# A change to a kernel

A Trainium2 kernel in raw Bass. Each change is traced through the code before it is run; then its result is given, and at the end why.

## The inputs

From the reference program:

~~~python
D_MODEL = 1024
BATCH = 1
SEQ = 256
DEPTH = 2
D_FF = ((8 * D_MODEL // 3 + 127) // 128) * 128
FFN_HALF = 0.5
N_SUB = 3
ML_HEADS = 4
ML_QK = D_MODEL // 2
ML_V = D_MODEL
ML_DK = ML_QK // ML_HEADS
ML_DV = ML_V // ML_HEADS
ML_CHUNK = 64
ML_IN = 2 * ML_QK + 2 * ML_V + 2 * ML_HEADS
MB_EXPAND = 2
MB_DI = MB_EXPAND * D_MODEL
MB_HEADDIM = 64
MB_HEADS = MB_DI // MB_HEADDIM
MB_GROUPS = 4
MB_HPG = MB_HEADS // MB_GROUPS
MB_STATE = 128
MB_CONV = 4
MB_CHUNK = 128
MB_CONV_DIM = MB_DI + 2 * MB_GROUPS * MB_STATE
MB_IN = 2 * MB_DI + 2 * MB_GROUPS * MB_STATE + MB_HEADS
N_MLSTM_LAYERS = (DEPTH + 1) // 2
N_MAMBA_LAYERS = DEPTH // 2
EPS = 1e-6
DEPTH_2 = 1
N_HEADS = 8
HEAD_DIM = 128
ATTN_WIDTH = N_HEADS * HEAD_DIM
CONV_WIDTH = 1024
CONV_K = 3
MOBA_BLOCK = 256
MOBA_TOPK = 3
Q_CHUNK = 8
N_BUCKETS = 32
MAX_DISTANCE = 128
IN_COLS = sum(IN_WIDTHS)
IN_OFFSETS = tuple(int(o) for o in np.cumsum(IN_WIDTHS)[:-1])
_drawn_inputs = setup_inputs
def setup_inputs(seed=0):
    out = dict(first_inputs(seed))
    for name, value in second_inputs(seed + 1).items():
        if name != "x":
            out[name + "_2"] = value
    return out
def setup_inputs(seed=0):
    import zlib
    import numpy as np
    out = dict(_drawn_inputs(seed))
    spreads = {}
    factors = {'mb_conv_b': 8.0, 'mb_D': 2.84, 'norm_g_2': 4.108, 'rel_bias_2': 14.412}
    for name, (base, spread) in spreads.items():
        noise = np.random.default_rng([zlib.crc32(name.encode()), seed]).standard_normal(out[name].shape)
        drawn = base * np.exp(spread * noise) if base else spread * noise
        out[name] = __import__('jax').numpy.asarray(drawn.astype(out[name].dtype))
    for name, factor in factors.items():
        out[name] = (out[name] * factor).astype(out[name].dtype)
    return out
~~~

## The kernel

This version passes the check below. Parts that the changes do not touch are left out, as marked.

~~~python
import numpy as np
from contextlib import ExitStack
import concourse.bass as bass
from concourse import mybir
F32 = mybir.dt.float32
F32R = mybir.dt.float32r
BF16 = mybir.dt.bfloat16
ALU = mybir.AluOpType
ACT = mybir.ActivationFunctionType
AX = mybir.AxisListType.X
P = 128
D = 1024
SEQ = 256
T = SEQ // P
KT = D // P
F = 2816
FB = 256
NF = F // FB
UNIT = 2048
SLOTS = 3
EPS = 1e-6
NEG = -1e30
H_ML, DK, DV = 4, 128, 256
# ... lines 24 to 27 left out
STAGES = 7
ROW_MOD = 0
ROW_C = ROW_MOD + 7 * 24
ROW_MBW = ROW_C + 16
# ... lines 32 to 38 stand in the diff
    def on(self, ins, k=1):
# ... lines 40 to 44 left out
    def enter(self, i, per):
        self.i, self.per, self.first = i, per, self.n
    def leave(self, steps):
        assert self.n - self.first == self.per, (self.n - self.first, self.per)
        self.n, self.i = self.first + self.per * steps, None
class Uses:
    def __init__(self, n):
        self.n, self.i, self.steps = [0] * n, None, 0
# ... lines 53 to 56 left out
    def enter(self, i, steps):
        self.i, self.steps = i, steps
    def leave(self):
        self.i = None
def build(nc, x_in, units, ada_units, rows, bcast, mlw, mlb, mbw, mbv, mbd, nw_ml, nw_mb, rel, onehot,
# ... lines 62 to 64 left out
    with ctx:
        def sb(name, shape, dt=F32):
# ... lines 67 to 72 left out
        xhi = sb("xhi", [P, 16, SEQ], F32R)
        xlo = sb("xlo", [P, 16, SEQ], F32R)
        hf = sb("hf", [P, KT, SEQ])
        x = sb("x", [P, T, D])
        gp = sb("gp", [P, 2, D])
# ... lines 78 to 83 left out
        ones = sb("ones", [P, SEQ])
        zero = sb("zero", [1, 512], BF16)
        negh = sb("negh", [P, 8])
        ssx = sb("ssx", [P, 8, 8])
# ... lines 88 to 91 left out
        ps = ctx.enter_context(nc.psum_tensor("ps", [P, 8, 512], F32))
        def m(off, *shape):
            n = int(np.prod(shape))
            assert off + n <= WORDS, off + n
            ap = M[:, off:off + n]
            return ap.rearrange("p (a b) -> p a b", b=shape[1]) if len(shape) == 2 else ap
        acc = m(0, 6144)
        araw = m(6144, 2, UNIT)
        brow = m(10240, 2, D)
        sil = m(12288, T, FB)
        g = m(12800, T, FB)
# ... lines 103 to 109 stand in the diff
        sm = m(13072, 8, 8)
# ... lines 111 to 127 left out
        hfl = hf[:, :, :].rearrange("p a b -> p (a b)")
# ... lines 129 to 141 left out
        oneh_sb = m(17024, REL)
# ... lines 143 to 148 stand in the diff
        w_hi = [sem(f"w_hi{s}") for s in range(SLOTS)]
        w_lo = [sem(f"w_lo{s}") for s in range(SLOTS)]
# ... lines 151 to 157 stand in the diff
            gt_ps gt_hi gt_lo
            ml_gate ml_na ml_e ml_u ml_l ml_rows ml_em ml_ct ml_cols ml_sc ml_nm ml_arg ml_E ml_ST ml_nd
# ... lines 160 to 164 left out
        S = {k: sem(k) for k in names}
        y_done = [sem(f"y_done{t}") for t in range(T)]
        x_new = [sem(f"x_new{t}") for t in range(T)]
        s1_ok = [sem(f"s1_ok{t}") for t in range(T)]
        sil_ok = [sem(f"sil_ok{t}") for t in range(T)]
        g_ok = [sem(f"g_ok{t}") for t in range(T)]
        pj_ok = [sem(f"pj_ok{b}") for b in range(2)]
        pj_free = [sem(f"pj_free{b}") for b in range(2)]
        KIND = ["ffn", "ml", "ffn", "ffn", "mb", "ffn", "hy"][:STAGES]
        FFN_NO = {0: 0, 2: 1, 3: 2, 5: 3}
# ... lines 175 to 177 left out
        ONE = 1
        LAST, used = {}, [0] * SLOTS
        for n_, kind_ in enumerate(KIND):
# ... lines 181 to 183 left out
            else:
                if kind_ == "hy":
                    used_before_hy = list(used)
                blocks, outs = {"ml": (6, 4), "mb": (10, 8), "hy": (20, 12)}[kind_]
# ... lines 188 to 193 left out
        def wait_y(eng, n, t):
            if t == 0:
# ... lines 196 to 211 stand in the diff
            us = Uses(SLOTS)
            aunit = [0]
            ua = Uses(2)
            def load(s, index):
                n = us.next(s)
                if us.i is not None or n > 0:
# ... lines 218 to 229 stand in the diff
                sp.dma_start(brow[:, :, :], bass.AP(bcast.tensor, k * 2 * D, [[0, P], [1, 2 * D]]))\
                  .then_inc(S["brow_in"], 16)
            sp.dma_start(vrow[:, :, :], rows.rearrange("(a p) n -> p a n", p=P)).then_inc(S["rows_in"], 16)
# ... lines 233 to 236 left out
            sp.dma_start(negr_sb[0:H_AT, :], negrow[:, :]).then_inc(S["bias_in"], 16)
            sp.dma_start(rel_sb[0:32, :], rel[:, :]).then_inc(S["bias_in"], 16)
            for a in range(2, 8):
# ... lines 240 to 249 stand in the diff
            sp.dma_start(mlw_sb[:, :, :], mlw).then_inc(S["mlc_in"], 16)
            sp.dma_start(mlb_sb[0:4, :], mlb[0:4, :]).then_inc(S["mlc_in"], 16)
            sp.dma_start(mlb_sb[32:36, :], mlb[4:8, :]).then_inc(S["mlc_in"], 16)
            sp.dma_start(mbw_sb[:, :, :], mbw).then_inc(S["mbc_in"], 16)
            sp.dma_start(mbv_sb[:, :], mbv).then_inc(S["mbc_in"], 16)
            sp.dma_start(mbd_sb[:, :], bass.AP(mbd.tensor, 0, [[0, P], [1, H_MB]])).then_inc(S["mbc_in"], 16)
# ... lines 256 to 289 stand in the diff
                        sp.wait_ge(S["tr_ok"], 2 * n + 2)
                        sp.dma_start(nwm, bass.AP(nw_mb.tensor, 0, [[0, P], [1, DI]])).then_inc(S["nwm_in"], 16)
                    if kind == "hy":
                        for t in range(T):
                            sp.wait_ge(x_new[t], n)
                        sp.wait_ge(S["scratch_out"], 16)
                        sp.dma_start(bmr[:, :, 0:P], bass.AP(scratch.tensor, 0, [[1, P], [REL, H_AT], [1, P]]))\
# ... lines 297 to 311 stand in the diff
                        unit[0] += 2
# ... lines 313 to 329 left out
        def _(pool):
# ... lines 331 to 345 left out
            def inv_rms(src, dst, count, ready):
# ... lines 347 to 350 left out
                pool.wait_ge(ready, taken[ready.name])
            for n, kind in enumerate(KIND):
# ... lines 353 to 362 stand in the diff
                    pool.tensor_tensor(og[:, 0, :], og[:, 0, :], nwl, ALU.mult).then_inc(S["ml_gw"], 1)
# ... lines 364 to 391 left out
        def _(act):
# ... lines 393 to 396 left out
            def hi(s):
                n = us.next(s)
                act.wait_ge(w_in[s], 16 * n + 16)
                if us.i is not None or n > 0:
                    act.wait_ge(w_used[s], n + CREDIT[s])
                act.activation(whi[:, s, :], raw[:, s, :], ACT.Copy).then_inc(w_hi[s], 1)
            def project(blocks, evacs, pb):
                with act.Fori(0, blocks) as i:
                    us.enter(i, blocks)
                    hi(0)
                    act.wait_ge(pj_ok[0], i + (pb + 1))
                    evacs(0, i)
                    n1 = i + us.n[1]
                    hi(1)
                    evacs(1, i)
                    us.leave()
# ... lines 413 to 422 left out
            def out_units(outs, more):
                for u in range(2, outs):
                    hi(u % SLOTS)
                if more:
                    hi(0)
# ... lines 428 to 435 stand in the diff
                        act.wait_ge(S["x_in"], 16)
                    else:
                        act.wait_ge(x_new[t], n)
                    act.activation(hfl[:, t * D:(t + 1) * D], x[:, t, :], ACT.Square,
                                   accum_out=ssx[:, n, t:t + 1]).then_inc(S["pre_ss"], 1)
                for half in range(2):
# ... lines 442 to 447 stand in the diff
                        if not (isinstance(done, int) and done == 0):
                            act.wait_ge(g_ok[t], done)
# ... lines 450 to 466 left out
                    act.wait_ge(w_used[2], us.n[2] + CREDIT[2])
                    act.wait_ge(S["gt_ps"], NF * f + NF)
# ... lines 469 to 475 stand in the diff
# ... lines 476 to 499 left out
                    act.wait_ge(S["ml_r"], 1)
                    for t in range(T):
                        for h in range(H_ML):
                            act.activation(hfl[:, (4 * t + h) * DV:(4 * t + h + 1) * DV],
                                           ps[:, 2 * t + h // 2, (h % 2) * DV:(h % 2 + 1) * DV], ACT.Square,
                                           scale=sm[:, 2, 4 * t + h:4 * t + h + 1],
                                           accum_out=sm[:, 3, 4 * t + h:4 * t + h + 1]).then_inc(S["ml_ss"], 1)
                    for q in range(2):
                        act.wait_ge(S["ml_tr"], q + 1)
                        act.activation(xhi[:, 4 * q:4 * q + 4, :], ps[:, 4 + 2 * q:6 + 2 * q, :], ACT.Copy)\
# ... lines 510 to 516 stand in the diff
# ... lines 517 to 576 left out
                if kind == "hy":
# ... lines 578 to 631 left out
                    for t in range(T):
                        act.wait_ge(S["hy_fx"], t + 1)
                        act.activation(hfl[:, t * D:(t + 1) * D], x[:, t, :], ACT.Square,
                                       accum_out=ssx[:, n, 4 + t:5 + t]).then_inc(S["hy_fs"], 1)
                else:
                    for t in range(T):
                        wait_y(act, n, t)
                        act.activation(hfl[:, t * D:(t + 1) * D], ps[:, 2 * t:2 * t + 2, :], ACT.Square,
                                       accum_out=ssx[:, n, 4 + t:5 + t]).then_inc(S["post_ss"], 1)
        @block.tensor
        def _(pe):
            us = Uses(SLOTS)
            pe.sem_inc(w_used[2], CREDIT[2])
            def mm(out, lhsT, rhs, start=False, stop=False):
                return pe.matmul(out, lhsT, rhs, start=start, stop=stop, skip_group_check=True)
# ... lines 647 to 650 left out
            def ready(s):
                pe.wait_ge(w_lo[s], us.next(s) + (1 + CREDIT[s]))
            def by_token(s, t, last):
                for kk in range(4):
                    k = 4 * s + kk
                    w = slice(kk * 512, kk * 512 + 512)
                    r = three(ps[:, 4 + t, :], xhi[:, k, t * P:(t + 1) * P], xlo[:, k, t * P:(t + 1) * P],
                              whi[:, s, w], wlo[:, s, w], start=(k == 0), stop=(k == 7))
                return r
# ... lines 660 to 711 left out
            def down(s, k, start=False, stop=False, done0=None):
                ready(s)
                for t in range(T):
                    for kk in range(2):
                        for n in range(2):
                            w = slice(kk * D + n * 512, kk * D + n * 512 + 512)
                            r = three(ps[:, 2 * t + n, :], xhi[:, k + kk, t * P:(t + 1) * P],
                                      xlo[:, k + kk, t * P:(t + 1) * P], whi[:, s, w], wlo[:, s, w],
                                      start=start and kk == 0, stop=stop and kk == 1)
# ... lines 721 to 738 stand in the diff
            pe.wait_ge(S["rows_in"], 16)
# ... lines 740 to 742 left out
# ... lines 743 to 749 stand in the diff
                for k in range(KT):
                    for t in range(T):
                        r = pe.transpose(ps[:, k // 2, (k % 2) * SEQ + t * P:(k % 2) * SEQ + (t + 1) * P],
# ... lines 753 to 760 stand in the diff
                            pe.wait_ge(S["hy_bm"], k - 1)
# ... lines 762 to 768 stand in the diff
                    b = NF * f
                    def turn(i):
                        for t in range(T):
                            pe.wait_ge(g_ok[t], i + (b + 1))
                        pe.wait_ge(S["gt_lo"], i + (b + ONE))
                        for kk in range(2):
                            for t in range(T):
                                r = pe.transpose(ps[:, 6, kk * SEQ + t * P:kk * SEQ + (t + 1) * P],
                                                 g[:, t, kk * P:(kk + 1) * P], ident[:, :])
                        r.then_inc(S["gt_ps"], 1)
# ... lines 779 to 782 left out
                    pe.wait_ge(S["pre_lo"], 2 * n + 2)
                    by_token(1, 0, True).then_inc(s1_ok[0], 1)
# ... lines 785 to 815 stand in the diff
                    pb = PROJ_BEFORE[n]
                    project(2, False, pb)
# ... lines 818 to 858 left out
                    for k in range(KT):
# ... lines 860 to 862 left out
                        if k % 4 == 3:
                            r.then_inc(S["ml_tr"], 1)
# ... lines 865 to 874 stand in the diff
                    pb = PROJ_BEFORE[n]
                    project(6, False, pb)
# ... lines 877 to 995 left out
        def _(dve):
            c = Count(S["acc_dve"])
            us = Uses(SLOTS)
            ua = Uses(2)
# ... lines 1000 to 1006 left out
            def lo(s):
                n = us.next(s)
# ... lines 1009 to 1022 stand in the diff
                        step(r)
                r.then_inc(a_used[s], 1)
# ... lines 1025 to 1030 stand in the diff
                        body(0, i)
                    lo(1)
                    if body:
# ... lines 1034 to 1039 stand in the diff
            def out_units(outs, more):
                for u in range(2, outs):
                    lo(u % SLOTS)
                if more:
                    lo(0)
                    lo(1)
            def mod_columns(k):
                r = ROW_MOD + 24 * k
                dve.wait_ge(S["mod_cols"], k + 1)
                mark(dve.tensor_tensor(shT[:, k, :], ps[:, 7, 0:8], cols[:, r:r + 8], ALU.add))
                step(dve.tensor_tensor(modc[:, :], ps[:, 7, 8:16], cols[:, r + 8:r + 16], ALU.add))
                dve.scalar_tensor_tensor(out=g1T[:, k, :], in0=modc[:, :], scalar=1.0, in1=cols[:, r + 16:r + 24],
# ... lines 1052 to 1064 stand in the diff
            def log1p(e, u, ln, z, u_ok, ln_ok):
                dve.tensor_scalar(u, e, 1.0, None, ALU.add).then_inc(u_ok, 1)
# ... lines 1067 to 1077 left out
            dve.wait_ge(S["wd_ps"], 1)
# ... lines 1079 to 1101 stand in the diff
                    for k in range(4 * half, 4 * half + 4):
                        r = dve.tensor_scalar(hf[:, k, :], ps[:, k // 2, (k % 2) * SEQ:(k % 2 + 1) * SEQ],
                                              g1T[:, n, k:k + 1], shT[:, n, k:k + 1], ALU.mult, ALU.add)
                    r.then_inc(S["pre_hf"], 1)
                for half in range(2):
                    dve.wait_ge(S["pre_hi"], 2 * n + half + 1)
# ... lines 1108 to 1162 stand in the diff
                    dve.wait_ge(S["mlc_in"], 64)
                    step(dve.tensor_scalar(G(1), ps[32:36, 7, 0:SEQ], mlb_sb[32:36, :], None, ALU.add))
# ... lines 1165 to 1171 left out
                    step(dve.tensor_tensor(G(8), G(0), G(7), ALU.subtract))
                    step(dve.tensor_tensor_scan(G(4), G(8), G(8), 0.0, ALU.max, ALU.max))
# ... lines 1174 to 1184 stand in the diff
                        e, q = E_ml[:, h, :], ps[:, h, 0:SEQ]
# ... lines 1186 to 1193 left out
                    for h in range(H_ML):
# ... lines 1195 to 1198 left out
                        if h:
# ... lines 1200 to 1205 stand in the diff
                                                  op0=ALU.mult, op1=ALU.max))
# ... lines 1207 to 1221 left out
                    for q in range(2):
                        dve.wait_ge(S["ml_hi"], q + 1)
# ... lines 1224 to 1230 stand in the diff
                    dve.wait_ge(S["mbc_in"], 48)
# ... lines 1232 to 1333 left out
                if kind == "hy":
# ... lines 1335 to 1420 left out
                    yb = vh
# ... lines 1422 to 1427 left out
                    for t in range(T):
                        dve.wait_ge(S["hy_fr"], t + 1)
# ... lines 1430 to 1442 stand in the diff
# ... lines 1443 to 1450 left out
    for j, (kind, _, rest) in enumerate(stages):
# ... lines 1452 to 1471 left out
        ffn = [_ffn_units(a["ffn_w1"][layer, s], a["ffn_w3"][layer, s], a["ffn_w2"][layer, s]) for s in range(2)]
# ... lines 1473 to 1484 left out
    def ada(w, n):
        return w.reshape(4, 2, P, 3 * n, D).transpose(3, 0, 2, 1, 4).reshape(-1, P, UNIT)
    ada_units = np.concatenate([ada(a["ada_w"][0], 3), ada(a["ada_w"][1], 3), ada(a["w_ada_2"][0], 1)])
# ... lines 1488 to 1495 left out
    bcast = np.stack([adab[:, 2], post], 1).reshape(1, -1)
# ... lines 1497 to 1506 left out
        x_in=a["x"].reshape(SEQ, D), units=units, ada_units=ada_units, rows=rows, bcast=bcast, mlw=mlw,
# ... lines 1508 to 1512 left out
    args = [nc.dram_tensor(k, v.shape, mybir.dt.from_np(v.dtype), kind="ExternalInput").ap() for k, v in arrays.items()]
# ... lines 1514 to 1517 left out
~~~

## The check

Each version is built for the chip and then run in the instruction-level simulator with its race detector on. The run must end, and the outputs must be finite and agree with the reference within bounds. A version can fail by a data race, a semaphore race, a deadlock, NaN or inf, wrong values, a read of memory that it has not written, or a refusal by the build. The simulator fills memory that was never written with NaN and refuses most reads of bytes that still belong to an earlier tile.

## Change 1, to the kernel above

~~~diff
--- before.py
+++ after.py
@@ -32,7 +32,8 @@
 ROW_HYW = ROW_MBW + 5 * CONV_F
 ROWS = 384
 assert ROW_HYW + 24 <= ROWS
-ADA_GROUPS = {0: (1, 2), 2: (3,), 3: (4, 5), 5: (6,)}
+ADA_PLAN = {0: (8, 2, 4), 2: (36, 0, 2), 3: (48, 4, NF - 1), 5: (72, 0, 2)}
+ADA_ML = 24
 class Count:
     def __init__(self, sem):
         self.sem, self.n, self.i, self.per = sem, 0, None, 0
@@ -103,7 +104,10 @@
         qkT = m(0, 8, SEQ)
         vv = m(2048, T, D)
         og = m(4096, T, D)
-        am = m(6144, T, D)
+        am = m(0, T, D)
+        acc2 = m(6144, 3072)
+        araw2 = [t_[:, 8:16, :].rearrange("p a b -> p (a b)") for t_ in (xhi, xlo)]
+        brow2 = m(16000, 2, D)
         E_ml = m(9216, H_ML, 384)
         gt = m(10752, 9, SEQ)
         colm = m(13056, T, 8)
@@ -143,6 +147,8 @@
         negr_sb = m(17408, REL)
         vrow = m(14712, 3, P)
         jrev = m(8192, P)
+        def yb_of(n):
+            return m(2048, T, D) if n == 1 else m(16000, T, D)
         def xn_of(n):
             return m(6144, T, D) if n == 6 else m(16000, T, D)
         w_in = [sem(f"w_in{s}") for s in range(SLOTS)]
@@ -151,7 +157,7 @@
         w_used = [sem(f"w_used{s}") for s in range(SLOTS)]
         a_in = [sem(f"a_in{s}") for s in range(2)]
         a_used = [sem(f"a_used{s}") for s in range(2)]
-        names = """x_in rows_in bias_in mlc_in mbc_in nwm_in scratch_in scratch_out bmr_in out_in brow_in
+        names = """x_in rows_in bias_in mlc_in mbc_in nwm_in scratch_in scratch_out bmr_in out_in brow_in brow2_in zero_acc2
             const zero_acc cols_tr cols_ok c_ok wd_ps wd_ok  acc_act acc_dve acc_pool
             post_ss post_rstd pre_ss pre_rstd xn_ok tr_ok pre_hf pre_hi pre_lo
             mod_cols mod_gate mods_ok gate_read gp_ok
@@ -196,16 +202,19 @@
                 eng.wait_ge(y_done[0], n + 1)
             else:
                 eng.wait_ge(w_used[LAST[n][0]], LAST[n][1])
-        MODS_BEFORE = {n_: 1 + sum(len(v) for k, v in ADA_GROUPS.items() if k < n_) for n_ in range(7)}
-        ADA_PEEL = {1: 2, 2: 4}
-        A_TOTAL = {}
-        at = [6, 6]
-        A_TOTAL[0] = tuple(at)
-        for n_ in (0, 2, 3, 5):
-            k = len(ADA_GROUPS[n_])
-            at = [at[0] + (12 if k == 2 else 11), at[1] + (12 if k == 2 else 1)]
-            for gr in ADA_GROUPS[n_]:
-                A_TOTAL[gr] = tuple(at)
+        GATES_BEFORE = [0, 2, 3, 4, 6, 6, 7]
+        def ada_steps(n):
+            two = ADA_PLAN[n][2]
+            return [(f_, k_, p_) for f_, k_, p_ in ((0, two, 2), (two, NF - 1 - two, 1)) if k_]
+        A_TOTAL = {"start": (4, 4)}
+        at = [4, 4]
+        for n_ in (0, 1, 2, 3, 5):
+            if n_ == 1:
+                at = [at[0] + 8, at[1] + 4]
+            else:
+                _, before_, two = ADA_PLAN[n_]
+                at = [at[0] + before_ // 2 + NF - 1, at[1] + before_ // 2 + two]
+            A_TOTAL[n_] = tuple(at)
         @block.sync
         def _(sp):
             unit = [0]
@@ -218,12 +227,14 @@
                     sp.wait_ge(w_lo[s], n + CREDIT[s])
                 sp.dma_start(raw[:, s, :], units[bass.ds(index, 1), :, :].rearrange("u p n -> p (u n)"))\
                   .then_inc(w_in[s], 16)
-            def load_ada(s, index):
+            def load_ada(s, index, place=(araw[:, 0, :], araw[:, 1, :])):
                 n = ua.next(s)
                 if ua.i is not None or n > 0:
                     sp.wait_ge(a_used[s], n)
-                sp.dma_start(araw[:, s, :], ada_units[bass.ds(index, 1), :, :].rearrange("u p n -> p (u n)"))\
-                  .then_inc(a_in[s], 16)
+                unit_ = ada_units[bass.ds(index, 1), :, :].rearrange("u p n -> p (u n)")
+                if place is araw2:
+                    unit_ = unit_.bitcast(F32R)
+                sp.dma_start(place[s], unit_).then_inc(a_in[s], 16)
             def load_brow(k):
                 if k:
                     sp.wait_ge(S["gp_ok"], k)
@@ -240,10 +251,9 @@
                 load_ada(a % 2, a)
             load(0, 0)
             load(1, 1)
-            for a in range(8, 12):
+            for a in range(8, 10):
                 load_ada(a % 2, a)
-            load_brow(0)
-            unit[0], aunit[0] = 2, 12
+            unit[0], aunit[0] = 2, 10
             sp.wait_ge(S["wd_ok"], 1)
             sp.wait_ge(S["cols_ok"], 1)
             sp.dma_start(nwl, bass.AP(nw_ml.tensor, 0, [[0, P], [1, D]])).then_inc(S["mlc_in"], 16)
@@ -256,34 +266,37 @@
             sp.dma_start(scratch[:, :], wdist[0:H_AT, :]).then_inc(S["scratch_out"], 16)
             for n, kind in enumerate(KIND):
                 if kind == "ffn":
-                    na = len(ADA_GROUPS[n])
-                    if n:
+                    if KIND[n - 1] != "ffn" and n:
                         for t in range(T):
                             sp.wait_ge(x_new[t], n)
-                    load_brow(MODS_BEFORE[n])
+                    if n == 2:
+                        sp.wait_ge(S["mod_gate"], 3)
                     load(0, unit[0])
                     load(1, unit[0] + 1)
-                    for a in range(ADA_PEEL[na]):
-                        load_ada(a % 2, aunit[0] + a)
+                    load_brow(GATES_BEFORE[n])
                     unit[0] += 2
-                    aunit[0] += ADA_PEEL[na]
-                    with sp.Fori(0, NF - 1) as i:
-                        us.enter(i, NF - 1)
-                        ua.enter(i, NF - 1)
-                        load(2, i * 3 + unit[0])
-                        load_ada(0, i * na + aunit[0])
-                        load(0, i * 3 + (unit[0] + 1))
-                        load(1, i * 3 + (unit[0] + 2))
-                        if na == 2:
-                            load_ada(1, i * na + (aunit[0] + 1))
-                        us.leave()
-                        ua.leave()
-                    unit[0] += 3 * (NF - 1)
-                    aunit[0] += na * (NF - 1)
+                    if n:
+                        for a in range(ADA_PLAN[n][1]):
+                            load_ada(a % 2, aunit[0])
+                            aunit[0] += 1
+                    for _, steps, per in ada_steps(n):
+                        with sp.Fori(0, steps) as i:
+                            us.enter(i, steps)
+                            ua.enter(i, steps)
+                            load(2, i * 3 + unit[0])
+                            load_ada(0, i * per + aunit[0])
+                            load(0, i * 3 + (unit[0] + 1))
+                            load(1, i * 3 + (unit[0] + 2))
+                            if per == 2:
+                                load_ada(1, i * per + (aunit[0] + 1))
+                            us.leave()
+                            ua.leave()
+                        unit[0] += 3 * steps
+                        aunit[0] += per * steps
                     load(2, unit[0])
                     unit[0] += 1
-                    if na == 2:
-                        load_brow(MODS_BEFORE[n] + 1)
+                    if n in (0, 3):
+                        load_brow(GATES_BEFORE[n] + 1)
                 else:
                     blocks, outs = {"ml": (6, 4), "mb": (10, 8), "hy": (20, 12)}[kind]
                     if kind == "mb":
@@ -297,15 +310,31 @@
                           .then_inc(S["bmr_in"], 16)
                         sp.dma_start(bmr[:, :, P:SEQ], bass.AP(scratch.tensor, P, [[1, P], [REL, H_AT], [1, P]]))\
                           .then_inc(S["bmr_in"], 16)
-                    with sp.Fori(0, blocks) as i:
-                        us.enter(i, blocks)
-                        load(0, i * 2 + unit[0])
-                        load(1, i * 2 + (unit[0] + 1))
-                        us.leave()
-                    unit[0] += 2 * blocks
+                    if kind == "ml":
+                        sp.wait_ge(S["tr_ok"], 2 * n + 2)
+                        sp.dma_start(brow2[:, :, :], bass.AP(bcast.tensor, 2 * 2 * D, [[0, P], [1, 2 * D]]))\
+                          .then_inc(S["brow2_in"], 16)
+                    for steps, per in ((4, 1), (2, 2)) if kind == "ml" else ((blocks, 0),):
+                        with sp.Fori(0, steps) as i:
+                            us.enter(i, steps)
+                            ua.enter(i, steps)
+                            load(0, i * 2 + unit[0])
+                            if per:
+                                load_ada(0, i * per + aunit[0], araw2)
+                            load(1, i * 2 + (unit[0] + 1))
+                            if per == 2:
+                                load_ada(1, i * per + (aunit[0] + 1), araw2)
+                            us.leave()
+                            ua.leave()
+                        unit[0] += 2 * steps
+                        aunit[0] += per * steps
                     for u in range(2, outs):
                         load(u % SLOTS, unit[0])
                         unit[0] += 1
+                        if kind == "ml":
+                            for s in range(2):
+                                load_ada(s, aunit[0], araw2)
+                                aunit[0] += 1
                     if kind != "hy":
                         load(0, unit[0])
                         load(1, unit[0] + 1)
@@ -353,10 +382,13 @@
                 for t in range(T):
                     pool.wait_ge(S["pre_ss"], 2 * n + t + 1)
                     inv_rms(ssx[:, n, t:t + 1], ssx[:, n, 2 + t:3 + t], D, S["pre_rstd"])
-                if kind == "ffn":
-                    k = MODS_BEFORE[n]
-                    pool.wait_ge(S["mod_gate"], k)
-                    pool.memset(acc, 0.0).then_inc(S["zero_acc"], 1)
+                if n in (2, 3, 5):
+                    pool.wait_ge(S["mod_gate"], GATES_BEFORE[n])
+                    pool.memset({2: acc, 3: acc[:, 3 * D:6 * D], 5: acc[:, 0:3 * D]}[n], 0.0).then_inc(S["zero_acc"], 1)
+                if n == 1:
+                    for s in range(2):
+                        pool.wait_ge(a_used[s], A_TOTAL[0][s])
+                    pool.memset(acc2, 0.0).then_inc(S["zero_acc2"], 1)
                 if kind == "ml":
                     pool.wait_ge(S["mlc_in"], 64)
                     pool.wait_ge(S["ml_og"], 1)
@@ -428,8 +460,6 @@
                     hi(1)
             act.wait_ge(S["cols_ok"], 1)
             act.activation(cT[:, :], cols[:, ROW_C:ROW_C + 16], ACT.Silu).then_inc(S["c_ok"], 1)
-            hi(0)
-            hi(1)
             for n, kind in enumerate(KIND):
                 for t in range(T):
                     if n == 0:
@@ -442,6 +472,9 @@
                     act.wait_ge(S["pre_hf"], 2 * n + half + 1)
                     act.activation(xhi[:, 4 * half:4 * half + 4, :], hf[:, 4 * half:4 * half + 4, :], ACT.Copy)\
                        .then_inc(S["pre_hi"], 1)
+                if n == 0:
+                    hi(0)
+                    hi(1)
                 if kind == "ffn":
                     f = FFN_NO[n]
                     def silu(t, done):
@@ -469,7 +502,7 @@
                     act.activation(xhi[:, 8:10, :], ps[:, 6, :], ACT.Copy).then_inc(S["gt_hi"], 1)
                     hi(2)
                 if kind == "ml":
-                    act.wait_ge(S["gp_ok"], MODS_BEFORE[n])
+                    act.wait_ge(S["gp_ok"], GATES_BEFORE[n])
                     act.wait_ge(S["ml_na"], 1)
                     act.activation(gt[0:4, 3, :], gt[0:4, 2, :], ACT.Exp).then_inc(S["ml_e"], 1)
                     act.wait_ge(S["ml_u"], 1)
@@ -510,7 +543,7 @@
                            .then_inc(S["ml_hi"], 1)
                     out_units(4, True)
                 if kind == "mb":
-                    act.wait_ge(S["gp_ok"], MODS_BEFORE[n])
+                    act.wait_ge(S["gp_ok"], GATES_BEFORE[n])
                     act.wait_ge(S["mb_na"], 1)
                     act.activation(dtt[0:H_MB, 2, :], dtt[0:H_MB, 1, :], ACT.Exp).then_inc(S["mb_e"], 1)
                     act.wait_ge(S["mbc_in"], 48)
@@ -721,18 +754,23 @@
                     if t == 0 and done0 is not None:
                         r.then_inc(done0, 1)
                 r.then_inc(w_used[s], 1)
-            def modulation(k, a):
+            def mod_sums(k):
+                return acc2 if k == 2 else acc[:, 3 * D * (k % 2):3 * D * (k % 2) + 3 * D]
+            def shift_scale(k, when):
                 for s in range(2):
-                    pe.wait_ge(a_used[s], A_TOTAL[k][s])
+                    pe.wait_ge(a_used[s], A_TOTAL[when][s])
                 if k:
                     pe.wait_ge(S["mods_ok"], k)
                 for q in range(16):
-                    r = mm(ps[:, 7, q:q + 1], acc[:, a + q * P:a + (q + 1) * P], ones[:, 0:1], start=True, stop=True)
+                    r = mm(ps[:, 7, q:q + 1], mod_sums(k)[:, q * P:(q + 1) * P], ones[:, 0:1], start=True, stop=True)
                 r.then_inc(S["mod_cols"], 1)
+            def gate(k, when):
+                for s in range(2):
+                    pe.wait_ge(a_used[s], A_TOTAL[when][s])
                 if k:
                     pe.wait_ge(S["gate_read"], k)
                 for q in range(2):
-                    r = mm(ps[:, 4 + q, :], ones[:, 0:P], acc[:, a + 2 * D + q * 512:a + 2 * D + (q + 1) * 512],
+                    r = mm(ps[:, 4 + q, :], ones[:, 0:P], mod_sums(k)[:, 2 * D + q * 512:2 * D + (q + 1) * 512],
                            start=True, stop=True)
                 r.then_inc(S["mod_gate"], 1)
             pe.wait_ge(S["const"], 5)
@@ -743,7 +781,6 @@
             pe.wait_ge(S["bias_in"], 48)
             mm(ps[0:H_AT, 5, 0:REL], rel_sb[0:32, :], oneh_sb[0:32, :], start=True, stop=True).then_inc(S["wd_ps"], 1)
             pe.wait_ge(S["wd_ok"], 1)
-            modulation(0, 0)
             for n, kind in enumerate(KIND):
                 pe.wait_ge(S["xn_ok"], 2 * n + 2)
                 xn = xn_of(n)
@@ -753,8 +790,10 @@
                                          xn[:, t, k * P:(k + 1) * P], ident[:, :])
                     if k % 4 == 3:
                         r.then_inc(S["tr_ok"], 1)
+                if n == 0:
+                    shift_scale(0, "start")
                 if kind == "hy":
-                    pe.wait_ge(S["gate_read"], MODS_BEFORE[n])
+                    pe.wait_ge(S["gate_read"], GATES_BEFORE[n])
                     pe.wait_ge(S["hy_gs"], 1)
                     for k in range(4):
                         if k >= 2:
@@ -762,7 +801,8 @@
                         mm(ps[:, 4 + k % 2, :], jrev, bmr[:, 2 * k:2 * k + 2, :], start=True, stop=True)\
                             .then_inc(S["hy_flip"], 1)
                     pe.wait_ge(S["hy_bm"], 4)
-                pe.wait_ge(S["gate_read"], MODS_BEFORE[n])
+                if n:
+                    pe.wait_ge(S["gate_read"], GATES_BEFORE[n])
                 pe.wait_ge(S["pre_lo"], 2 * n + 1)
                 if kind == "ffn":
                     f = FFN_NO[n]
@@ -785,31 +825,40 @@
                     by_token(1, 1, True).then_inc(w_used[1], 1)
                     for q in range(4):
                         mm(ps[:, q, :], zero[0:1, 0:P], zero[0:1, :], start=True)
-                    with pe.Fori(0, NF - 1) as i:
-                        us.enter(i, NF - 1)
-                        ready(0)
-                        for t in range(T):
-                            pe.wait_ge(g_ok[t], i + (b + 1))
-                            r = by_token(0, t, False)
-                        r.then_inc(w_used[0], 1)
-                        turn(i)
-                        ready(1)
-                        by_token(1, 0, True).then_inc(s1_ok[0], 1)
-                        by_token(1, 1, True).then_inc(w_used[1], 1)
-                        pe.wait_ge(S["gt_lo"], i + (b + 1 + ONE))
-                        down(2, 8)
-                        us.leave()
+                    for first, steps, _ in ada_steps(n):
+                        with pe.Fori(0, steps) as i:
+                            us.enter(i, steps)
+                            ready(0)
+                            for t in range(T):
+                                pe.wait_ge(g_ok[t], i + (b + first + 1))
+                                r = by_token(0, t, False)
+                            r.then_inc(w_used[0], 1)
+                            turn(i + first)
+                            ready(1)
+                            by_token(1, 0, True).then_inc(s1_ok[0], 1)
+                            by_token(1, 1, True).then_inc(w_used[1], 1)
+                            pe.wait_ge(S["gt_lo"], i + (b + first + 1 + ONE))
+                            down(2, 8)
+                            us.leave()
                     turn(NF - 1)
-                    for q, k in enumerate(ADA_GROUPS[n][:1]):
-                        modulation(k, 0)
+                    if n == 0:
+                        gate(0, 0)
+                        shift_scale(1, 0)
+                    else:
+                        k = {2: 3, 3: 4, 5: 6}[n]
+                        shift_scale(k, n)
+                        gate(k, n)
                     pe.wait_ge(S["gt_lo"], b + NF + ONE)
                     down(2, 8, stop=True, done0=y_done[0])
-                    for k in ADA_GROUPS[n][1:]:
-                        modulation(k, 3 * D)
+                    if n == 0:
+                        gate(1, 0)
+                    if n == 3:
+                        shift_scale(5, n)
+                        gate(5, n)
                 if kind == "ml":
                     pe.wait_ge(S["mlc_in"], 64)
                     pe.wait_ge(S["pre_lo"], 2 * n + 2)
-                    pe.wait_ge(S["mods_ok"], MODS_BEFORE[n])
+                    pe.wait_ge(S["mods_ok"], GATES_BEFORE[n])
                     for k in range(KT):
                         r = mm(ps[0:36, 7, 0:SEQ], mlw_sb[:, k, :], hf[:, k, :], start=(k == 0), stop=(k == 7))
                     r.then_inc(S["ml_gate"], 1)
@@ -865,10 +914,12 @@
                     for u in range(4):
                         pe.wait_ge(S["ml_lo"], u // 2 + 1)
                         down(u % SLOTS, 2 * u, start=(u == 0), stop=(u == 3), done0=y_done[0] if u == 3 else None)
+                    shift_scale(2, 1)
+                    gate(2, 1)
                 if kind == "mb":
                     pe.wait_ge(S["mbc_in"], 48)
                     pe.wait_ge(S["pre_lo"], 2 * n + 2)
-                    pe.wait_ge(S["mods_ok"], MODS_BEFORE[n])
+                    pe.wait_ge(S["mods_ok"], GATES_BEFORE[n])
                     for k in range(KT):
                         r = mm(ps[0:H_MB, 7, 0:SEQ], mbw_sb[:, k, :], hf[:, k, :], start=(k == 0), stop=(k == 7))
                     r.then_inc(S["mb_gate"], 1)
@@ -1009,14 +1060,14 @@
                 dve.wait_ge(w_hi[s], n + 1)
                 dve.tensor_tensor(wlo[:, s, :], raw[:, s, :], whi[:, s, :].bitcast(F32), ALU.subtract)\
                    .then_inc(w_lo[s], 1)
-            def ada(s, a, k0, after):
+            def ada(s, a, k0, after, total=acc, place=(araw[:, 0, :], araw[:, 1, :])):
                 n = ua.next(s)
                 dve.wait_ge(a_in[s], 16 * n + 16)
                 if after is not None:
                     dve.wait_ge(a_used[after[0]], after[1])
-                sums = acc[:, bass.ds((a // 4) * D, D)]
+                sums = total[:, bass.ds((a // 4) * D, D)]
                 for kk in range(2):
-                    r = dve.scalar_tensor_tensor(out=sums, in0=araw[:, s, kk * D:(kk + 1) * D],
+                    r = dve.scalar_tensor_tensor(out=sums, in0=place[s][:, kk * D:(kk + 1) * D].bitcast(F32),
                                                  scalar=cT[:, bass.ds((a % 4) * 2 + (k0 + kk), 1)], in1=sums,
                                                  op0=ALU.mult, op1=ALU.add)
                     if kk == 0:
@@ -1025,6 +1076,7 @@
             def project(blocks, body=None, per=0):
                 with dve.Fori(0, blocks) as i:
                     us.enter(i, blocks)
+                    ua.enter(i, blocks)
                     c.enter(i, per)
                     lo(0)
                     if body:
@@ -1034,6 +1086,7 @@
                         body(1, i)
                     c.leave(blocks)
                     us.leave()
+                    ua.leave()
             def after_piece(p):
                 if p % 4 in (1, 3):
                     lo((0, 1)[p % 4 == 3])
@@ -1052,13 +1105,17 @@
                                          op0=ALU.add, op1=ALU.mult).then_inc(S["mods_ok"], 1)
             def mod_gate(k):
                 dve.wait_ge(S["mod_gate"], k + 1)
-                dve.wait_ge(S["brow_in"], 16 * k + 16)
-                dve.tensor_tensor(gp[:, k % 2, :], ps[:, 4:6, :].rearrange("p a b -> p (a b)"), brow[:, 0, :], ALU.add)\
+                bw = brow2 if k == 2 else brow
+                if k == 2:
+                    dve.wait_ge(S["brow2_in"], 16)
+                else:
+                    dve.wait_ge(S["brow_in"], 16 * (k + 1 - (k > 2)))
+                dve.tensor_tensor(gp[:, k % 2, :], ps[:, 4:6, :].rearrange("p a b -> p (a b)"), bw[:, 0, :], ALU.add)\
                    .then_inc(S["gate_read"], 1)
                 dve.wait_ge(S["gate_read"], k + 1)
                 if k < 6:
                     dve.scalar_tensor_tensor(out=gp[:, k % 2, :], in0=gp[:, k % 2, :],
-                                             scalar=1.0 if k in (1, 4) else 0.5, in1=brow[:, 1, :],
+                                             scalar=1.0 if k in (1, 4) else 0.5, in1=bw[:, 1, :],
                                              op0=ALU.mult, op1=ALU.mult).then_inc(S["gp_ok"], 1)
                 else:
                     dve.tensor_copy(gp[:, k % 2, 0:1], gp[:, k % 2, 0:1]).then_inc(S["gp_ok"], 1)
@@ -1079,23 +1136,31 @@
             dve.tensor_tensor(wdist[0:H_AT, :], ps[0:H_AT, 5, 0:REL], negr_sb[0:H_AT, :], ALU.add).then_inc(S["wd_ok"], 1)
             dve.wait_ge(S["c_ok"], 1)
             dve.wait_ge(S["zero_acc"], 1)
-            last = None
-            for a in range(12):
-                ada(a % 2, a, 0, last)
-                last = (a % 2, ua.n[a % 2])
-                if a == 7:
-                    lo(0)
-                    lo(1)
-            mod_columns(0)
-            mod_gate(0)
-            for n, kind in enumerate(KIND):
-                xn = xn_of(n)
+            last = [None]
+            def ada_one(s, *args, **kw):
+                ada(s, *args[:2], last[0], *args[2:], **kw)
+                last[0] = (s, ua.n[s])
+            def normed_x(n):
                 if n == 0:
                     dve.wait_ge(S["x_in"], 16)
+                if n == 2:
+                    dve.wait_ge(S["gp_ok"], 3)
                 for t in range(T):
                     dve.wait_ge(S["pre_rstd"], 2 * n + t + 1)
-                    dve.tensor_scalar(xn[:, t, :], x[:, t, :], ssx[:, n, 2 + t:3 + t], None, ALU.mult)\
+                    dve.tensor_scalar(xn_of(n)[:, t, :], x[:, t, :], ssx[:, n, 2 + t:3 + t], None, ALU.mult)\
                        .then_inc(S["xn_ok"], 1)
+            ada_one(0, 0, 0)
+            normed_x(0)
+            for a in range(1, 8):
+                ada_one(a % 2, a, 0)
+            mod_columns(0)
+            for n, kind in enumerate(KIND):
+                if n == 3:
+                    ada_one(0, 0, 0)
+                if n:
+                    normed_x(n)
+                if n == 3:
+                    ada_one(1, 1, 0)
                 dve.wait_ge(S["mods_ok"], n + 1)
                 for half in range(2):
                     dve.wait_ge(S["tr_ok"], 2 * n + half + 1)
@@ -1108,55 +1173,67 @@
                     s_ = slice(4 * half, 4 * half + 4)
                     dve.tensor_tensor(xlo[:, s_, :], hf[:, s_, :], xhi[:, s_, :].bitcast(F32), ALU.subtract)\
                        .then_inc(S["pre_lo"], 1)
-                if n in (1, 4):
-                    mod_columns(n + 1)
-                    mod_gate(n + 1)
+                if n == 0:
+                    lo(0)
+                    lo(1)
+                if n == 1:
+                    mod_gate(1)
+                if n == 4:
+                    mod_columns(5)
+                    mod_gate(5)
                 if kind == "ffn":
                     f = FFN_NO[n]
                     b = NF * f
-                    na = len(ADA_GROUPS[n])
-                    k0 = 8 if ADA_GROUPS[n] == (6,) else 0
+                    k0 = 8 if n == 5 else 0
+                    a_next = {0: 8, 2: 12, 3: 2, 5: 0}[n]
                     def gate_up(t, i):
                         dve.wait_ge(sil_ok[t], i + 1)
                         if t == 0 and not (isinstance(i, int) and i == 0):
                             dve.wait_ge(S["gt_ps"], i)
                         dve.tensor_tensor(g[:, t, :], sil[:, t, :], ps[:, 4 + t, FB:2 * FB], ALU.mult)\
                            .then_inc(g_ok[t], 1)
+                    if ADA_PLAN[n][1]:
+                        for a in range(2):
+                            ada_one(a, a_next, k0)
+                            a_next += 1
                     lo(0)
                     gate_up(0, b)
                     lo(1)
                     gate_up(1, b)
-                    dve.wait_ge(S["zero_acc"], f + 2)
-                    last = None
-                    for a in range(ADA_PEEL[na]):
-                        ada(a % 2, a, k0, last)
-                        last = (a % 2, ua.n[a % 2])
-                    dve.wait_ge(a_used[last[0]], last[1])
-                    with dve.Fori(0, NF - 1) as i:
-                        us.enter(i, NF - 1)
-                        ua.enter(i, NF - 1)
-                        c.enter(i, na)
-                        lo(2)
-                        before = (1, i + ua.n[1]) if na == 2 else (0, i + ua.n[0])
-                        ada(0, i * na + ADA_PEEL[na], k0, before)
-                        dve.wait_ge(S["gt_hi"], i + (b + 1))
-                        dve.tensor_tensor(xlo[:, 8:10, :], ps[:, 6, :].rearrange("p (a b) -> p a b", b=SEQ),
-                                          xhi[:, 8:10, :].bitcast(F32), ALU.subtract).then_inc(S["gt_lo"], 1)
-                        lo(0)
-                        gate_up(0, i + (b + 1))
-                        gate_up(1, i + (b + 1))
-                        lo(1)
-                        if na == 2:
-                            ada(1, i * na + (ADA_PEEL[na] + 1), k0, (0, i + (ua.n[0] - (NF - 1) + 1)))
-                        c.leave(NF - 1)
-                        ua.leave()
-                        us.leave()
+                    if n:
+                        dve.wait_ge(S["zero_acc"], FFN_NO[n] + 1)
+                    for first, steps, per in ada_steps(n):
+                        dve.wait_ge(a_used[last[0][0]], last[0][1])
+                        with dve.Fori(0, steps) as i:
+                            us.enter(i, steps)
+                            ua.enter(i, steps)
+                            c.enter(i, per)
+                            lo(2)
+                            ada(0, i * per + a_next, k0, (per - 1, i + ua.n[per - 1]))
+                            dve.wait_ge(S["gt_hi"], i + (b + first + 1))
+                            dve.tensor_tensor(xlo[:, 8:10, :], ps[:, 6, :].rearrange("p (a b) -> p a b", b=SEQ),
+                                              xhi[:, 8:10, :].bitcast(F32), ALU.subtract).then_inc(S["gt_lo"], 1)
+                            lo(0)
+                            gate_up(0, i + (b + first + 1))
+                            gate_up(1, i + (b + first + 1))
+                            lo(1)
+                            if per == 2:
+                                ada(1, i * per + (a_next + 1), k0, (0, i + (ua.n[0] - steps + 1)))
+                            c.leave(steps)
+                            ua.leave()
+                            us.leave()
+                        a_next += per * steps
+                        last[0] = (per - 1, ua.n[per - 1])
                     dve.wait_ge(S["gt_hi"], b + NF)
                     dve.tensor_tensor(xlo[:, 8:10, :], ps[:, 6, :].rearrange("p (a b) -> p a b", b=SEQ),
                                       xhi[:, 8:10, :].bitcast(F32), ALU.subtract).then_inc(S["gt_lo"], 1)
                     lo(2)
-                    mod_columns(ADA_GROUPS[n][0])
-                    mod_gate(ADA_GROUPS[n][0])
+                    if n == 0:
+                        mod_gate(0)
+                        mod_columns(1)
+                    else:
+                        mod_columns({2: 3, 3: 4, 5: 6}[n])
+                        mod_gate({2: 3, 3: 4, 5: 6}[n])
                 if kind == "ml":
                     G = lambda j: gt[0:4, j, :]
                     dve.wait_ge(S["ml_gate"], 1)
@@ -1174,11 +1251,19 @@
                     dve.tensor_tensor(G(2), G(4), G(7), ALU.add).then_inc(S["ml_rows"], 1)
                     dve.wait_ge(S["ml_em"], 1)
                     dve.tensor_scalar(G(2), G(4), -1.0, None, ALU.mult).then_inc(S["ml_rows"], 1)
-                    project(2)
+                    def ada_ml(b, i):
+                        if b == 0:
+                            ada(0, i + ml_a[0], 0, (0, i + ua.n[0]), acc2, araw2)
+                    ml_a = [0]
+                    dve.wait_ge(S["zero_acc2"], 1)
+                    dve.wait_ge(a_used[last[0][0]], last[0][1])
+                    project(2, ada_ml, 1)
+                    ml_a[0] = 2
                     dve.wait_ge(S["ml_ct"], 1)
                     dve.tensor_copy(colm[:, :, :], ps[:, 7, 256:272].rearrange("p (a b) -> p a b", b=8))\
                        .then_inc(S["ml_cols"], 1)
-                    project(2)
+                    project(2, ada_ml, 1)
+                    last[0] = (0, ua.n[0])
                     dve.wait_ge(S["ml_cols"], 1)
                     def exponent(h):
                         dve.wait_ge(S["ml_nm"], h + 1)
@@ -1200,6 +1285,7 @@
                             after_piece(2 * h - 1)
                         dve.wait_ge(S["ml_nd"], h + 1)
                         dve.tensor_copy(sm[:, 0, h:8:4], ps[:, 6 + h % 2, 384:386]).then_inc(S["ml_den"], 1)
+                        ada_one(h % 2, 4 + h, 0, total=acc2, place=araw2)
                     after_piece(7)
                     dve.wait_ge(S["ml_den"], H_ML)
                     step(dve.scalar_tensor_tensor(out=sm[:, 1, :], in0=sm[:, 0, :], scalar=-1.0, in1=sm[:, 0, :],
@@ -1224,7 +1310,9 @@
                         dve.tensor_tensor(xlo[:, 4 * q:4 * q + 4, :], ps[:, 4 + 2 * q:6 + 2 * q, :].rearrange(
                             "p a (c b) -> p (a c) b", b=SEQ), xhi[:, 4 * q:4 * q + 4, :].bitcast(F32), ALU.subtract)\
                            .then_inc(S["ml_lo"], 1)
-                    out_units(4, True)
+                    for u in (2, 3, 4, 5):
+                        lo((2, 0, 0, 1)[u - 2])
+                        ada_one(u % 2, 6 + u, 0, total=acc2, place=araw2)
                 if kind == "mb":
                     R = lambda j: dtt[0:H_MB, j, :]
                     dve.wait_ge(S["mb_gate"], 1)
@@ -1430,13 +1518,16 @@
                         dve.scalar_tensor_tensor(out=yb[:, t, :], in0=x[:, t, :], scalar=ssx[:, n, 6 + t:7 + t],
                                                  in1=gp[:, 1, :], op0=ALU.mult, op1=ALU.mult).then_inc(S["hy_out"], 1)
                 else:
-                    yb = m(16000, T, D)
+                    yb = yb_of(n)
                     for t in range(T):
                         dve.wait_ge(S["post_rstd"], 2 * n + t + 1)
                         step(dve.scalar_tensor_tensor(out=yb[:, t, :], in0=ps[:, 2 * t:2 * t + 2, :]
                                                       .rearrange("p a b -> p (a b)"), scalar=ssx[:, n, 6 + t:7 + t],
                                                       in1=gp[:, n % 2, :], op0=ALU.mult, op1=ALU.mult))
                         dve.tensor_tensor(x[:, t, :], x[:, t, :], yb[:, t, :], ALU.add).then_inc(x_new[t], 1)
+                    if n == 1:
+                        mod_columns(2)
+                        mod_gate(2)
 def _halves(w):
     k, n = w.shape
     return w.reshape(2, 4, P, n // 512, 512).transpose(3, 0, 2, 1, 4).reshape(-1, P, UNIT)
~~~

### Trace

1. Hunks in order.
- Tables: `ADA_PLAN`, `ADA_ML`.
- `am` moves to `m(0)`. New: `acc2` = 6144..9216, `araw2` = `xhi`/`xlo` blocks 8..15, `brow2` = 16000..18048, `yb_of(1)` = 2048..4096. New semaphores `brow2_in`, `zero_acc2`.
- `GATES_BEFORE`, `ada_steps`, `A_TOTAL`.
- SP: fewer early ada loads, split loops, ada loads in the ml stage, `x_new` wait only after a non-ffn stage.
- Pool: partial memsets, and `acc2` zeroed at n=1.
- ACT: first `hi(0)`, `hi(1)` moved; waits renumbered.
- PE: `modulation` split into `shift_scale` (bank 7) and `gate` (banks 4, 5).
- DVE: matching ada placement, `mod_gate`, `yb_of`.

2. Do the unit counts agree? Start: units 0..7, plus 8 and 9 prefetched, so `aunit` is 10. Stage 0 has steps (4 by 2) and (6 by 1): 10..17 and 18..23. ml: 4 + 2·2 + 2·2 = 12, giving 24..35. n=2: 2·2 + 8 = 12. n=3: 4 + 10·2 = 24. n=5: 12. The total is 84, the size of `ada_units` (36+36+12). They agree.

3. Do slots agree with `A_TOTAL`? Start (4,4). Stage 0: (4+1+10, 4+1+4) = (15,9). ml on DVE: two `project(2, ada_ml, 1)` give four on slot 0; `ada_one(h % 2, 4 + h)` gives 2+2; `ada_one(u % 2, 6 + u)` gives 2+2; so (23,13). SP loads in the same slot order. Then (33,15), (45,27), (55,29). No wait asks for more than arrives.

4. Do the sums land where PE reads? `(a // 4) * D`: stage 0 has a=8..23, finishing group 0 in acc[0:3072] and filling group 1 above it. n=2 starts at 12, so group 3 is in the upper half, as k%2=1 gives. n=3 runs 0..23: group 4 low, group 5 high. n=5 runs 0..11: group 6 low, with `k0` 8. Group 2 uses `acc2`. Correct.

5. Zeroing. `zero_acc` reaches 2, 3, 4 at n=2, 3, 5; DVE waits `FFN_NO[n] + 1` = 2, 3, 4. At n=3 the early `ada_one(0, 0, 0)` precedes that wait, but writes the low half, zeroed at n=2, while Pool clears `acc[:, 3 * D:6 * D]`. The ranges are disjoint. Group 3 was read before `mod_gate` 4, which Pool awaits.

6. Does `acc2` collide with `araw` (6144..10240)? Pool first waits `a_used` (15,9), so every stage 0 read is over, and DVE waits `zero_acc2`. Reloading `araw` at n=2 follows `sp.wait_ge(S["mod_gate"], 3)`, after PE read `acc2`. Closed on both sides.

7. Do `araw2` loads hit live `xhi`/`xlo`? Stage 0's last `down(2, 8, ...)` reads blocks 8, 9. SP waits `tr_ok` 4, which needs xn of n=1, hence `x_new`, hence that down. ml's printed uses stay in blocks 0..7. Refilling blocks 8, 9 at n=2 comes after PE's `shift_scale(2, 1)` has waited for (23,13). The DMA has F32R on both sides, so SP casts nothing; DVE reads through `bitcast(F32)`.

8. `brow2` lies on xn of n=1, read out by `tr_ok` 4. yb of n=1 therefore goes to 2048, over V, whose readers precede the output downs. xn of n=2 overwrites `brow2` only after `gp_ok` 3. `am` on `qkT` is written after the heads; the score reads precede the normalisers in data flow. The exact ml waits and the other ml buffers are left out.

9. Can SP and DVE lock in ml? Step 5 loads raw 0, ada 28, raw 1, ada 29; step 6 loads raw 0, ada 30, raw 1, ada 31. DVE takes 28 at h=0, which frees ada 30's slot. `after_piece(1)` frees raw 0 for step 6 before h=2 asks for 30. `after_piece(3)` frees raw 1 before h=3 asks for 31. Tail: raw 2, 32, 33, raw 0, 34, 35, raw 0, raw 1. DVE: lo 2, 32, lo 0, 33, lo 0, 34, lo 1, 35. The second raw 0 is behind the load of 35, which needs 33 consumed; 33 comes before that `lo(0)`. No cycle.

10. Other cycles. Start: `ada_one(0, 0, 0)`, `normed_x(0)`, a=1..7; PE transposes, then needs (4,4), then `mod_columns(0)`. `load(0, 2)` needs the `lo(0)` after `pre_lo`; units 8, 9 are already issued. n=3: unit 48 needs `gp_ok` 4, given at the end of n=2. All progress.

11. Peeled loops: stage 0 has first=0, steps=4, then first=4, steps=6; `g_ok`, `gt_lo` and `gt_hi` targets include `first`, with last in-loop `gate_up` index b+10, then `turn(10)`. ACT's single ten-trip loop matches. The ada chain waits `(per - 1, i + ua.n[per - 1])` before `ua.next`: first 5+i on slot 1, later 9+i on slot 0. `c.enter(i, per)` matches one `step` per ada.

12. PSUM. `gate(0, 0)` writes banks 4, 5 after `turn(NF - 1)` waited for `g_ok`, so SiLU and DVE reads are over. `gate(1, 0)` waits `gate_read` 1. In ml, `gate(2, 1)` and bank 7 follow `ml_lo` 2, while the post-norm reads banks 0..3. The Trainium skill says different banks do not collide. `mods_ok` and `gate_read` targets 2,3,4,6,6,7 are met; at n=4, DVE gives gate 5 after `pre_lo`.

13. `brow_in`: `16 * (k + 1 - (k > 2))` gives 16, 32, 48, 64, 80, 96 for k=0,1,3,4,5,6, exactly SP's loads. gp halves alternate: k=2 writes gp[0] after stage 1 has used gp[1].

14. Skipped `x_new` wait at n=3: weights are guarded by `w_lo`, `araw` by `a_used`, `brow` by `gp_ok`. Nothing else depended on it.

15. Forecast: no fault was followed to a failure. The riskiest new access is the ada DMA into `xhi`/`xlo` during ml, closed by `sp.wait_ge(S["tr_ok"], 2 * n + 2)` and `a_used`. The remaining doubt is in the omitted ml layout. The version should pass.

Verdict before the run: it passes the check (chance of passing: 80 in 100).

### Result

The version was refused by the build.

~~~text
ValueError: only gpsimd can initiate dmas that cast (dtypes that differ, or float32r to float32r), but attempted to cast in_=AP(tensor=DRamTensorHandle(name='ada_units', shape=VecI64([84, 128, 2048]), dtype=dt.float32r, base_partition=0, manual_sbuf_range=None, manual_base_name=None, donated_from=None), offset=RuntimeValue(val=BinaryOp(left=RuntimeValue(val=BinaryOp(left=RuntimeValue(val=RegisterHandles(handles=(RegisterHandle(name="SP_SP___fori_202_i_snap_205", engine=SP),)), min_val=0, max_val=3, guaranteed_mod_val=0, out_of_modulus=1), right=RuntimeValue(val=24, min_val=24, max_val=24, guaranteed_mod_val=0, out_of_modulus=24), op=add), min_val=24, max_val=27, guaranteed_mod_val=0, out_of_modulus=1), right=RuntimeValue(val=262144, min_val=262144, max_val=262144, guaranteed_mod_val=0, out_of_modulus=262144), op=mult), min_val=6291456, max_val=7077888, guaranteed_mod_val=0, out_of_modulu
  line 1606, in kernel: build(nc, *args, out)
  line 218, in build: @block.sync
  line 323, in _: load_ada(0, i * per + aunit[0], araw2)
  line 237, in load_ada: sp.dma_start(place[s], unit_).then_inc(a_in[s], 16)
~~~

## Trying a fix

The message says that a DMA not issued by gpsimd may not cast, and that float32r to float32r counts as a cast. `load_ada(0, i * per + aunit[0], araw2)` is on `sp`; its base 24 and loop range 0 to 3 are the first ml loop. Its input prints as `float32r` over `[84, 128, 2048]`; the message is cut before the output. Change 1 added `unit_.bitcast(F32R)`, while `araw2` takes views of `xhi` and `xlo`, both F32R, so source and destination are F32R. Every later `araw2` load shares this helper. A repair that leaves the load on `sp` can have plain F32 on both sides. Bitcasting only the source back would leave differing dtypes, so `araw2` itself becomes an F32 view, the source keeps its own dtype, and DVE's bitcast, now redundant, goes too.

~~~diff
--- before.py
+++ after.py
@@ -107,5 +107,5 @@
         am = m(0, T, D)
         acc2 = m(6144, 3072)
-        araw2 = [t_[:, 8:16, :].rearrange("p a b -> p (a b)") for t_ in (xhi, xlo)]
+        araw2 = [t_[:, 8:16, :].bitcast(F32).rearrange("p a b -> p (a b)") for t_ in (xhi, xlo)]
         brow2 = m(16000, 2, D)
         E_ml = m(9216, H_ML, 384)
@@ -233,6 +233,4 @@
                     sp.wait_ge(a_used[s], n)
                 unit_ = ada_units[bass.ds(index, 1), :, :].rearrange("u p n -> p (u n)")
-                if place is araw2:
-                    unit_ = unit_.bitcast(F32R)
                 sp.dma_start(place[s], unit_).then_inc(a_in[s], 16)
             def load_brow(k):
@@ -1068,5 +1066,5 @@
                 sums = total[:, bass.ds((a // 4) * D, D)]
                 for kk in range(2):
-                    r = dve.scalar_tensor_tensor(out=sums, in0=place[s][:, kk * D:(kk + 1) * D].bitcast(F32),
+                    r = dve.scalar_tensor_tensor(out=sums, in0=place[s][:, kk * D:(kk + 1) * D],
                                                  scalar=cT[:, bass.ds((a % 4) * 2 + (k0 + kk), 1)], in1=sums,
                                                  op0=ALU.mult, op1=ALU.add)
~~~

Both DMA sides become float32 over the same 2048 words per partition, so SP copies bytes without a cast and DVE reads the same words. `bitcast(F32)` on slices of `xhi` is already used in the kernel, and `rearrange` then joins adjacent dimensions. No address, count or wait changes. The build stopped in the SP block, so faults in later blocks or in the left-out ml and start-up layout, such as an overlap with `brow2` or the earlier `normed_x(0)`, may still show. Chance of passing: 73 in 100.

The patched version was refused by the build.

~~~text
DOES NOT COMPILE: [INTERNAL_ERROR] [NCC_INLA001] Unhandled exception with message: === BIR verification failed ===
Reason: Instruction output is consumed by FP32r matmult I-2107 but is not rounded to FP32r
Instruction: I-228
Opcode: DMACopy
Instruction Source: (DMACopy: I-228)Source Kernel "kernel:"File "kernel.py",line 235
Output index: 0
Argument AP:
Access Pattern: [[4096,128],[1,2048]]
Offset: 2048
Memory Location: {xhi}@SB<0,90240>(128x16384)#Internal DebugInfo: <xhi||[128, 16, 256]>
~~~

### A second try, on top of the first

The first cause was right but its patch fell short: the cast refusal is gone, and the verifier now refuses the patched load. DMACopy I-228, from `load_ada`, writes unrounded words to `xhi` at offset 2048, block 8, and FP32r matmul I-2107 reads `xhi`. Change 1 set this off by placing `araw2` in memory that feeds such matmuls; `xlo` has the same slip. Raw ada units need plain F32 memory. Both slots now share 16000..18048, free after `tr_ok` 4, so SP must also await the other slot's `a_used`. `brow2` moves to raw slot 2, after `w_lo[2]` and before `gp_ok` 3 releases reuse. DVE must take 34 before its third tail `lo`, since SP issues that unit after 35. Loading through gpsimd would round the weights.

~~~diff
--- before.py
+++ after.py
@@ -107,6 +107,6 @@
         am = m(0, T, D)
         acc2 = m(6144, 3072)
-        araw2 = [t_[:, 8:16, :].bitcast(F32).rearrange("p a b -> p (a b)") for t_ in (xhi, xlo)]
-        brow2 = m(16000, 2, D)
+        araw2 = [m(16000, UNIT)] * 2
+        brow2 = raw[:, 2, :].rearrange("p (a b) -> p a b", b=D)
         E_ml = m(9216, H_ML, 384)
         gt = m(10752, 9, SEQ)
@@ -311,6 +311,4 @@
                     if kind == "ml":
                         sp.wait_ge(S["tr_ok"], 2 * n + 2)
-                        sp.dma_start(brow2[:, :, :], bass.AP(bcast.tensor, 2 * 2 * D, [[0, P], [1, 2 * D]]))\
-                          .then_inc(S["brow2_in"], 16)
                     for steps, per in ((4, 1), (2, 2)) if kind == "ml" else ((blocks, 0),):
                         with sp.Fori(0, steps) as i:
@@ -318,8 +316,11 @@
                             ua.enter(i, steps)
                             load(0, i * 2 + unit[0])
+                            if per == 2:
+                                sp.wait_ge(a_used[1], i + ua.n[1])
                             if per:
                                 load_ada(0, i * per + aunit[0], araw2)
                             load(1, i * 2 + (unit[0] + 1))
                             if per == 2:
+                                sp.wait_ge(a_used[0], i + (ua.n[0] - steps + 1))
                                 load_ada(1, i * per + (aunit[0] + 1), araw2)
                             us.leave()
@@ -332,6 +333,11 @@
                         if kind == "ml":
                             for s in range(2):
+                                sp.wait_ge(a_used[1 - s], ua.n[1 - s])
                                 load_ada(s, aunit[0], araw2)
                                 aunit[0] += 1
+                    if kind == "ml":
+                        sp.wait_ge(w_lo[2], us.n[2] + CREDIT[2])
+                        sp.dma_start(brow2[:, :, :], bass.AP(bcast.tensor, 2 * 2 * D, [[0, P], [1, 2 * D]]))\
+                          .then_inc(S["brow2_in"], 16)
                     if kind != "hy":
                         load(0, unit[0])
@@ -1310,6 +1316,9 @@
                            .then_inc(S["ml_lo"], 1)
                     for u in (2, 3, 4, 5):
-                        lo((2, 0, 0, 1)[u - 2])
+                        if u < 4:
+                            lo((2, 0)[u - 2])
                         ada_one(u % 2, 6 + u, 0, total=acc2, place=araw2)
+                    lo(0)
+                    lo(1)
                 if kind == "mb":
                     R = lambda j: dtt[0:H_MB, j, :]
~~~

No DMA touches `xhi` or `xlo` now. In the second ml loop SP waits for slot 1 at 9 and 10 and slot 0 at 20 and 21, each met by the unit before. The tail pairs 32 to 35 with consumers that need nothing behind them. Remaining risks are a left-out user of words 16000 to 18048 during ml, the hidden bookkeeping of `Uses`, and faults elsewhere that the two build refusals have hidden. Chance of passing: 66 in 100.

The patched version passed the check.

The run confirms that the patch cures both refusals for the check; the version was not run on a chip. It gives up `araw2` in `xhi`/`xlo`, the early `brow2` load, and prefetch from unit 29 to 35. No run tested the added waits or the moved `lo` alone. "each met by the unit before" is false of slot 1 at 9, met in stage 0. "consumers that need nothing behind them" is false of unit 33: DVE reaches it only after a `lo(0)` whose raw unit SP issues behind 33. That closes no cycle, because this raw load does not wait for 33 to be used. That words 16000 to 18048 are free rests partly on left-out lines.

## Why change 1 failed

Two rules decide. The Trainium skill's DMA page says that a float32r source is read as float32, so a float32r destination always casts, and that a cast is SWDGE only. Equal dtypes therefore do not make an SP copy into float32r memory plain. The builder enforces this.

The second rule comes from the verifier in the second refusal: a DMA that loads a kernel input, as I-228 does, and whose output an FP32r matmul consumes must round it to FP32r. A float32 view of `xhi` satisfies the builder but leaves unrounded words in a tensor that such matmuls read. That these matmuls never want the ada words did not satisfy it.

Before the change, the ada units landed in `araw`, which is `m(6144, 2, UNIT)`, and no printed matmul reads `araw`. The printed writes to `xhi` and `xlo` came from ACT and DVE, through their F32R views. The patched version puts the ada units back in words of `M`, so both rules are met.

On a chip. The build refuses this version, so no program exists and nothing reaches a chip.

The trace in hindsight. Step 7 went wrong: "The DMA has F32R on both sides, so SP casts nothing". It assumed that equal dtypes mean no cast. The printed code had what the first refusal needed: `xhi` and `xlo` declared `F32R`, and the issuer `sp`. The step also asked only whether blocks 8..15 were live. It did not ask whether raw words may land in a tensor that FP32r matmuls read, which is what the second refusal is about. Step 15 picked the right access as riskiest but tested only its ordering.

The unit and slot counts in steps 2 and 3 recount correctly: 84 units, and (15,9), (23,13), (33,15), (45,27), (55,29). The patched version keeps them. Step 9's order holds for two separate buffers; with one shared buffer the load of unit 35 waits until unit 34 is used, so the tail needed DVE to use 34 before its third `lo`.

To carry over. When a change gives an SP or ACT DMA a float32r destination, count it as a cast that only gpsimd may issue, even if the source is bitcast to float32r as well. Check the declared dtype of any buffer newly reused as a DMA landing place, and whether FP32r matmuls read that tensor: viewing it as float32 removes the cast but leaves the words unrounded, and here the build refused that too.
